# A change to a kernel

A Trainium2 kernel in Tile. Each change is traced through the code before it is run; then its result is given, and at the end why.

## The inputs

From the reference program:

~~~python
D_MODEL = 1024
BATCH = 1
SEQ = 512
DEPTH = 2
HEAD_DIM = 64
N_Q_HEADS = 8
N_KV_HEADS = 2
GQA_GROUP = N_Q_HEADS // N_KV_HEADS
WINDOW = 128
ROPE_THETA = 10000.0
RET_HEADS = 4
RET_QK_DIM = 128
RET_V_DIM = 2 * RET_QK_DIM
RET_CHUNK = 128
RET_THETA = 10000.0
D_FF = 4 * D_MODEL
EPS = 1e-6
ATT_Q = N_Q_HEADS * HEAD_DIM
ATT_KV = N_KV_HEADS * HEAD_DIM
RET_QK = RET_HEADS * RET_QK_DIM
RET_V = RET_HEADS * RET_V_DIM
SPLIT_SIZES = (ATT_Q, ATT_KV, ATT_KV, RET_QK, RET_QK, RET_V, RET_V, D_MODEL, D_MODEL)
W_IN = sum(SPLIT_SIZES)
SPLIT_POINTS = tuple(int(v) for v in np.cumsum(SPLIT_SIZES)[:-1])
GRID_W = 64
CTX_LEN = 256
D_MIX = D_MODEL
D_MLSTM = D_MIX // 2
D_NA = D_MIX - D_MLSTM
H_MLSTM = D_MLSTM // HEAD_DIM
H_NA = D_NA // HEAD_DIM
N_GATE = 4 * H_MLSTM
D_IN = 4 * D_MLSTM + 3 * D_NA + N_GATE
MLSTM_CHUNK = 64
NA_ROWS_MAX = 8
NA_COLS = 16
D_FF_2 = 4 * D_MODEL
N_MOD = 6
ROPE_BASE = 10000.0
F_BIAS_LO = 3.0
F_BIAS_HI = 6.0
_drawn_inputs = setup_inputs
def setup_inputs(seed=0):
    out = dict(first_inputs(seed))
    for name, value in second_inputs(seed + 1).items():
        if name != "x":
            out[name + "_2"] = value
    return out
def setup_inputs(seed=0):
    import zlib
    import numpy as np
    out = dict(_drawn_inputs(seed))
    spreads = {}
    factors = {'sinks': 6.938,
     'norm1_g_2': 5.777,
     'mlstm_norm_g_2': 8.0,
     'rpb_2': 8.0,
     'norm2_g_2': 4.381,
     'final_g_2': 2.844}
    for name, (base, spread) in spreads.items():
        noise = np.random.default_rng([zlib.crc32(name.encode()), seed]).standard_normal(out[name].shape)
        drawn = base * np.exp(spread * noise) if base else spread * noise
        out[name] = jnp.asarray(drawn.astype(out[name].dtype))
    for name, factor in factors.items():
        out[name] = (out[name] * factor).astype(out[name].dtype)
    return out
~~~

## The kernel

This version passes the check below. Parts that the changes do not touch are left out, as marked.

~~~python
import itertools
import numpy as np
import concourse.bass as bass
from concourse import mybir
F32 = mybir.dt.float32
F32R = mybir.dt.float32r
AF = mybir.ActivationFunctionType
ALU = mybir.AluOpType
AX = mybir.AxisListType
PSUM = bass.MemoryType.PSUM
NEG = -1.0e30
EPS = 1e-6
T = 512
D = 1024
KT = 8
NU = 53
FF = 4096
Z_IN = 6912
def host_constants():
    c = {}
    c["c_id"] = np.eye(128, dtype=np.float32)
    pos = np.arange(T, dtype=np.float64)
# ... lines 23 to 30 left out
    ret = np.stack([np.cos(ang), np.sin(ang) * sgn[:, None]], 1)
    c["c_rot"] = np.concatenate([rope, ret], 1).astype(np.float32)
    q = np.arange(128)[:, None]
    k = np.arange(256)[None]
    rel = q + 128 - k
    c["c_band"] = np.where((rel >= 0) & (rel < 128), 0.0, NEG).astype(np.float32)
    lg = np.log(1.0 - 2.0 ** (-5.0 - np.arange(4)))
    j = np.arange(128)[:, None]
    i = np.arange(T)[None]
    d = np.where(i >= j, np.exp(lg[:, None, None] * np.maximum(i - j, 0)[None]), 0.0)
    c["c_dec"] = np.ascontiguousarray((d * 128.0 ** -0.5).transpose(1, 0, 2)).astype(np.float32)
    tok = np.arange(T)
    invf = 10000.0 ** (-np.arange(16) / 16.0)
    ang = np.concatenate([invf[:, None] * (tok // 64)[None], invf[:, None] * (tok % 64)[None]], 0)
    ang = ang[p % 32]
    sgn = np.where((p % 64) < 32, -1.0, 1.0)
    c["c_axial"] = np.stack([np.cos(ang), np.sin(ang) * sgn[:, None]], 1).astype(np.float32)
    s = np.arange(128)[:, None]
    t = np.arange(128)[None]
    c["c_tri"] = np.stack([np.where(t >= s, 0.0, NEG), np.where(t <= s, 0.0, NEG)], 1).astype(np.float32)
    rst = np.ones((64, T))
    rst[:32, 0::128] = 0.0
    rst[32:, 127::128] = 0.0
    c["c_rst"] = rst.astype(np.float32)
    sel = np.zeros((64, 8, 128))
    for pr in range(4):
        for d in range(2):
            for m in range(128):
                sel[32 * d + 2 * pr + m // 64, 2 * pr + d, m] = 1.0
    c["c_sel"] = sel.astype(np.float32)
    qc = (np.arange(128) % 16)[:, None]
    def win(lo, kc):
        return np.where((kc >= lo) & (kc <= lo + 15), 0.0, NEG)
    def patch(c0, w):
        return np.tile(np.arange(c0, c0 + w), 8)[None]
    first = np.maximum(qc, 8)
    last = np.minimum(qc, 8)
    c["c_win"] = np.concatenate([win(first, patch(16, 16)), win(first, patch(8, 8)),
                                 win(qc, patch(0, 16)), win(qc, patch(16, 16)),
                                 win(last, patch(0, 16)), win(last, patch(16, 8))], 1).astype(np.float32)
    return c
def lay_out(a):
    r = np.pad(np.asarray(a), ((0, 0), (0, 0), (0, 0), (8, 8)))
    return np.ascontiguousarray(r[:, :, ::-1, ::-1])
def woven(main, nmain, side, nside):
    j = 0
    for i, _ in enumerate(main):
        while side is not None and j * nmain < (i + 1) * nside:
            j += 1
            if next(side, StopIteration) is StopIteration:
                side = None
        yield
    if side is not None:
        yield from side
def weave(main, nmain, side, nside):
    run(woven(main, nmain, side, nside))
def run(*gens):
    for g in gens:
        for _ in g:
            pass
def staged(n, *stages):
    for i in range(n + len(stages) - 1):
        for d in reversed(range(len(stages))):
            if 0 <= i - d < n:
                stages[d](i - d)
        yield
def chain(*gens):
    for g in gens:
        yield from g
class Net:
    def __init__(self, tc, A, out):
        self.tc = tc
        self.nc = tc.nc
        self.A = A
        self.out = out
        self.n = 0
        self.marks = None
    def mark(self, label):
        if self.marks is not None:
            self.marks.append((self.nc.next_id(), label))
    def nm(self, base):
        self.n += 1
        return f"{base}_{self.n}"
    def pool(self, name, bufs=1, space=None):
        if space is None:
            return self.tc.tile_pool(name=name, bufs=bufs)
        return self.tc.tile_pool(name=name, bufs=bufs, space=space)
    def t(self, pool, shape, dt=F32, tag=None, bufs=None):
        tag = tag or self.nm("t")
        kw = {} if bufs is None else {"bufs": bufs}
        return pool.tile(shape, dt, name=self.nm(tag), tag=tag, **kw)
    def u(self, n=T, dt=F32):
        return self.t(self.up, [128, T], dt, "u")[:, :n]
    def ps(self, tag):
        return self.t(self.pp[tag], [128, 512], F32, tag)
    def packed(self, n):
        while True:
            if n == T:
                yield self.u()
            else:
                two = self.u()
                yield two[:, 0:n]
                yield two[:, n : 2 * n]
    def pair(self, n):
        if n == T:
            return self.u(T, F32R), self.u(T, F32R)
        t = self.u(T, F32R)
        return t[:, 0:n], t[:, n : 2 * n]
    def split(self, src, n=T, into=None):
        nc = self.nc
        hi, lo = into or self.pair(n)
        nc.scalar.activation(hi, src, AF.Copy)
        nc.vector.tensor_tensor(lo, src, hi.bitcast(F32), op=ALU.subtract)
        return hi, lo
    def scaled_split(self, src, g):
        nc = self.nc
        hi, lo = self.pair(T)
        nc.scalar.activation(hi, src, AF.Copy, scale=g)
        nc.vector.scalar_tensor_tensor(lo, src, g, hi.bitcast(F32), op0=ALU.mult, op1=ALU.subtract)
        return hi, lo
    def w_load(self, ap, kt, cols):
        st = self.t(self.wp, [128, 2048], F32, "wst", 2)
        v = st[:, : kt * cols].rearrange("p (k c) -> p k c", k=kt)
        self.nc.sync.dma_start(out=v, in_=ap.rearrange("(k p) c -> p k c", p=128))
        return v
    def w_split(self, v, kt, cols):
        nc = self.nc
        hi = self.t(self.wp, [128, 1024], F32R, "whi", 3)
        lo = self.t(self.wp, [128, 1024], F32R, "wlo", 3)
        h = hi[:, : kt * cols].rearrange("p (k c) -> p k c", k=kt)
        l = lo[:, : kt * cols].rearrange("p (k c) -> p k c", k=kt)
        nc.scalar.activation(h, v, AF.Copy)
        nc.vector.tensor_tensor(l, v, h.bitcast(F32), op=ALU.subtract)
        return h, l
    def w_tiles(self, ap, kt):
        C = ap.shape[1]
        per = 2048 // (kt * 128)
        for c0 in range(0, C, per * 128):
            n = min(per * 128, C - c0)
            v = self.w_load(ap[:, c0 : c0 + n], kt, n)
            for j in range(0, n, 128):
                yield self.w_split(v[:, :, j : j + 128], kt, 128)
    def mm3(self, ps, wh, wl, xh, xl, first, last):
        mm = self.nc.tensor.matmul
        mm(out=ps, lhsT=wh, rhs=xh, start=first, stop=False)
        mm(out=ps, lhsT=wh, rhs=xl, start=False, stop=False)
        mm(out=ps, lhsT=wl, rhs=xh, start=False, stop=last)
    def gemm_t(self, w, xs, n, kt, order=None):
        wh, wl = w
        ps = self.ps("g")[:, :n]
        order = list(order or range(kt))
        for k in order:
            self.mm3(ps, wh[:, k], wl[:, k], xs[k][0], xs[k][1], k == order[0], k == order[-1])
        return ps
    def products(self, ap, xs, n, kt, sink, order=None):
        for i, w in enumerate(self.w_tiles(ap, kt)):
            sink(i, self.gemm_t(w, xs, n, kt, order))
            yield
    def tok_products(self, ap, xs, nb, evac):
        cols = ap.shape[1]
        kper = 1024 // cols
# ... lines 192 to 195 left out
        mm = self.nc.tensor.matmul
        for b in range(nb):
# ... lines 198 to 206 left out
            yield
    def sq_acc(self, acc, src, first, n=T):
        nc = self.nc
        if first:
            nc.scalar.activation(acc, src, AF.Square)
        else:
            s = self.u(n)
            nc.scalar.activation(s, src, AF.Square)
            nc.vector.tensor_tensor(acc, acc, s, op=ALU.add)
    def rstd_cols(self, col, v, n):
        nc = self.nc
        sh = list(col.shape)
        m, s, y = [self.t(self.sp, [128, 16], F32, f"rs{i}", 2)[:, : sh[1]] for i in range(3)]
        nc.vector.tensor_scalar(m, v, 1.0 / n, EPS, op0=ALU.mult, op1=ALU.add)
        nc.scalar.activation(s, m, AF.Sqrt)
        nc.vector.reciprocal(s, s)
        nc.vector.tensor_tensor(y, s, s, op=ALU.mult)
        nc.vector.tensor_tensor(y, y, m, op=ALU.mult)
        nc.vector.tensor_scalar(y, y, -0.5, 1.5, op0=ALU.mult, op1=ALU.add)
        nc.vector.tensor_tensor(col, s, y, op=ALU.mult)
    def tok_sums(self, ps, accs, nb):
        mm = self.nc.tensor.matmul
        for b in range(nb):
            for i, a in enumerate(accs):
                mm(out=ps[:, b : b + 1], lhsT=a[:, b * 128 : (b + 1) * 128], rhs=self.ones[:, 0:1],
                   start=i == 0, stop=i == len(accs) - 1)
    def bcast(self, ps, col, nb):
        for b in range(nb):
            self.nc.tensor.matmul(out=ps[:, b * 128 : (b + 1) * 128],
                                  lhsT=col[:, b : b + 1].broadcast_to([128, 128]),
                                  rhs=self.ident, start=True, stop=True)
    def rms_end(self, acc, square=False, n=T):
        nc = self.nc
        nb = n // 128
# ... lines 241 to 250 left out
        row = self.u(n)
        nc.vector.tensor_copy(row, pb[:, :n])
        return col, row
    def transposes(self, srcs, n):
        for k in range(KT):
            ps = self.ps("g")
            for b in range(n // 128):
                self.nc.tensor.transpose(ps[:, b * 128 : (b + 1) * 128],
                                         srcs[b][k // 4][:, (k % 4) * 128 : (k % 4 + 1) * 128], self.ident)
            yield k, ps[:, :n]
    def load_tokens(self, ap, n):
        srcs = []
        for b in range(n // 128):
            srcs.append([self.u(), self.u()])
            for c in range(2):
                self.nc.sync.dma_start(out=srcs[b][c], in_=ap[b * 128 : (b + 1) * 128, c * T : (c + 1) * T])
        return srcs
    def get_x(self, d, n=T):
        src = self.packed(n)
        xs = []
        for k in range(KT):
            xs.append(next(src))
            self.nc.sync.dma_start(out=xs[k], in_=d[k])
        return xs
    def put_x(self, xs, d):
        for k in range(KT):
            self.nc.sync.dma_start(out=d[k], in_=xs[k])
    def swap_dma(self, dst, src, kind):
        dma = self.nc.sync.dma_start
        if kind == 0:
            for b in range(4):
                dma(out=dst[32 * b : 32 * b + 32], in_=src[32 * (b ^ 1) : 32 * (b ^ 1) + 32])
        else:
            dma(out=dst[0:128:2], in_=src[1:128:2])
            dma(out=dst[1:128:2], in_=src[0:128:2])
    def rotate(self, ps, cos, sin, kind):
        nc = self.nc
        z, zs = self.u(), self.u()
        nc.scalar.activation(z, ps, AF.Copy)
        self.swap_dma(zs, z, kind)
        nc.vector.tensor_tensor(z, z, cos, op=ALU.mult)
        nc.gpsimd.tensor_tensor(zs, zs, sin, op=ALU.mult)
        nc.vector.tensor_tensor(z, z, zs, op=ALU.add)
        return z
    def key_pairs(self, z, p0, n):
        nc = self.nc
        h2, l2 = self.pair(n)
        src = z[p0 : p0 + 64]
        nc.scalar.activation(h2[0:64], src, AF.Copy)
        nc.scalar.activation(h2[64:128], src, AF.Copy)
        same = h2[p0 : p0 + 64].bitcast(F32)
        nc.vector.tensor_tensor(l2[0:64], src, same, op=ALU.subtract)
        nc.vector.tensor_tensor(l2[64:128], src, same, op=ALU.subtract)
        return h2, l2
    def query_stack(self, z, p0, n, perm=None):
        nc = self.nc
        qs = self.u(n, F32R)
        o = 64 - p0
        src = z[p0 : p0 + 64]
        a, b = qs[p0 : p0 + 64], qs[o : o + 64]
        if perm is not None:
            src, a, b = perm(src, False), perm(a, True), perm(b, True)
        nc.scalar.activation(a, src, AF.Copy)
        nc.vector.tensor_tensor(b, src, a.bitcast(F32), op=ALU.subtract)
        return qs
    def consts(self):
        nc, A = self.nc, self.A
        cp = self.cp
        self.ident = self.t(cp, [128, 128])
        nc.sync.dma_start(out=self.ident, in_=A["c_id"])
        self.ones = self.t(cp, [128, 1])
        nc.gpsimd.memset(self.ones, 1.0)
    def attention(self, zq, zk, av, sink8, ao):
        nc = self.nc
        V = nc.vector
        mm = nc.tensor.matmul
        keys, qs, pairs, units = {}, {}, {}, {}
        def prep(p):
            if p % 2 == 0:
                keys[p // 2] = self.key_pairs(zk, 64 * (p // 2), T)
            qs[p] = [self.query_stack(zq[p], 64 * j, T) for j in range(2)]
        def scores(i):
            p, b = divmod(i, 4)
            if i == 0:
                prep(0)
            if b == 0:
                pairs[p] = [self.t(self.bp, [128, 4, 2], F32, tag, 3) for tag in ("mx", "den")]
            if b == 2 and p < 3:
                prep(p + 1)
            kh, kl = keys[p // 2]
            nb = 1 if b == 0 else 2
            nk = 128 * nb
            k0 = (b + 1 - nb) * 128
            S = self.ps("s").rearrange("p (j k) -> p j k", j=2)
            mx, den = pairs[p][:2]
            ss = self.u().rearrange("p (j k) -> p j k", j=2)
            nm = self.t(self.bp, [128, 2], F32, "nm", 3)
            for j in range(2):
                lq = qs[p][j][:, b * 128 : (b + 1) * 128]
                mm(out=S[:, j, :nk], lhsT=lq, rhs=kh[:, k0 : k0 + nk], start=True, stop=False)
                mm(out=S[:, j, :nk], lhsT=lq, rhs=kl[:, k0 : k0 + nk], start=False, stop=True)
            for j in range(2):
                V.tensor_tensor_reduce(ss[:, j, :nk], S[:, j, :nk], self.band[:, 256 - nk :], 1.0,
                                       sink8[:, 2 * p + j : 2 * p + j + 1], ALU.add, ALU.max, mx[:, b, j : j + 1])
            V.tensor_scalar(nm, mx[:, b], -0.125, None, op0=ALU.mult)
            for j in range(2):
                nc.scalar.activation(ss[:, j, :nk], ss[:, j, :nk], AF.Exp, bias=nm[:, j : j + 1], scale=0.125,
                                     accum_out=den[:, b, j : j + 1])
            units[i] = (nb, k0, ss)
        def turn(i):
            nb, k0, ss = units[i]
            pt = self.ps("t")
            for c in range(nb):
                for j in range(2):
                    nc.tensor.transpose(pt[:, (2 * c + j) * 128 : (2 * c + j + 1) * 128],
                                        ss[:, j, c * 128 : (c + 1) * 128], self.ident)
            P = self.u()
            if i % 2 == 0:
                nc.scalar.activation(P[:, : 256 * nb], pt[:, : 256 * nb], AF.Copy)
            else:
                V.tensor_copy(P[:, : 256 * nb], pt[:, : 256 * nb])
            units[i] = (nb, k0, P)
        def values(i):
            p, b = divmod(i, 4)
            nb, k0, P = units[i]
            if b == 0:
                pairs[p].append(self.na_pair())
            po = pairs[p][2]
            g = 64 * (p // 2)
            for j in range(2):
                for c in range(nb):
                    mm(out=po[:, b, j], lhsT=P[:, (2 * c + j) * 128 : (2 * c + j + 1) * 128],
                       rhs=av[:, k0 // 128 + c, g : g + 64], start=c == 0, stop=c == nb - 1)
            if b == 3:
                mx, den, _ = pairs[p]
                V.tensor_tensor(mx, sink8[:, 2 * p : 2 * p + 2].unsqueeze(1).broadcast_to([128, 4, 2]), mx, op=ALU.subtract)
                nc.scalar.activation(mx, mx, AF.Exp, scale=0.125)
                V.tensor_tensor(den, den, mx, op=ALU.add)
                pairs[p] = self.na_norm(po, den, 4)
        def finish(i):
            if i % 4 == 3:
                self.na_finish(pairs[i // 4], 4, None, ao)
# ... lines 393 to 431 left out
    def silu_gate(self, ps, row):
        nc = self.nc
        z, s = self.u(), self.u()
        nc.vector.tensor_tensor(z, ps, row, op=ALU.mult)
        nc.scalar.activation(s, z, AF.Sigmoid)
        nc.gpsimd.tensor_tensor(z, z, s, op=ALU.mult)
        return z
    def sig_gate(self, ps, row):
        nc = self.nc
        z = self.u()
        nc.vector.tensor_tensor(z, ps, row, op=ALU.mult)
        nc.scalar.activation(z, z, AF.Sigmoid)
        return z
    def mlp(self, w1, w2, xs, n, done, parts=4):
        nc = self.nc
        F = FF // parts
        for q in range(parts):
            us = []
            def up(i, ps):
                r = self.u(n)
                nc.scalar.activation(r, ps, AF.Relu)
                nc.vector.tensor_tensor(r, r, ps, op=ALU.mult)
                us.append(self.split(r, n))
            yield from self.products(w1[:, q * F : (q + 1) * F], xs, n, KT, up)
            yield from self.products(w2[q * F : (q + 1) * F, :], us, n, F // 128, lambda m, ps: done(q, m, ps))
# ... lines 457 to 487 left out
    def final_norm(self, xs, acc, hx):
        _, row = self.rms_end(acc)
        yield
        acc = self.u()
        for k in range(KT):
            self.nc.vector.scalar_tensor_tensor(xs[k], xs[k], self.gm[:, 4, k : k + 1], row, op0=ALU.mult, op1=ALU.mult)
            self.sq_acc(acc, xs[k], k == 0)
            yield
        yield from self.modulate(xs, acc, self.mods[0], 0, 0, T, hx)
        self.put_x(xs, self.xd)
# ... lines 498 to 501 left out
        col, row = self.rms_end(acc)
# ... lines 503 to 513 left out
        def projections():
            for h in range(4):
                for o in (768, 1280):
                    yield from self.products(
                        w_in[:, o + 128 * h : o + 128 * h + 128], hs, T, KT,
                        lambda i, ps: qk.append(self.split(self.rotate(ps, rot[:, 2], rot[:, 3], 1))))
                v = self.t(self.bp, [128, 4, 256], F32, "rv", 4)
                vs.append(v)
                yield from self.tok_products(
                    w_in[:, 1792 + 256 * h : 2048 + 256 * h], hs, 4,
                    lambda b, ps: nc.scalar.activation(v[:, b], ps, AF.Copy, scale=col[:, b : b + 1]))
# ... lines 525 to 529 left out
        def ret_gates(h):
            return self.products(w_in[:, 2816 + 256 * h : 3072 + 256 * h], hs, T, KT,
                                 lambda i, ps: gates.append(self.silu_gate(ps, row)))
        def mix_gates(m):
            for o in (3840, 4864):
                yield from self.products(w_in[:, o + 128 * m : o + 128 * m + 256], hs, T, KT,
                                         lambda i, ps: sg.append(self.sig_gate(ps, row)))
        def ret(h):
            return self.retention(h, qk[2 * h], qk[2 * h + 1], vs[h], lambda: gates[2 * h : 2 * h + 2], rt)
# ... lines 539 to 543 left out
        mx = []
# ... lines 545 to 565 left out
        hs = []
        def add_mix(m, ps):
            nc.vector.tensor_tensor(xs[m], xs[m], ps, op=ALU.add)
            hs.append(self.scaled_split(xs[m], gm[:, 2 + l, m : m + 1]))
            self.sq_acc(acc, xs[m], m == 0)
        run(self.products(A["w_out"][l], mx, T, KT, add_mix))
        _, r2 = self.rms_end(acc, square=True)
# ... lines 573 to 575 left out
        def done(q, m, ps):
            t = self.u()
            nc.vector.tensor_tensor(t, ps, r2, op=ALU.mult)
            nc.vector.tensor_tensor(xs[m], xs[m], t, op=ALU.add)
            if q == 3:
                if l == 0:
                    nxt.append(self.scaled_split(xs[m], gm[:, 1, m : m + 1]))
                self.sq_acc(acc2, xs[m], m == 0)
# ... lines 584 to 590 left out
    def store_x(self, xs, dst):
        nc = self.nc
        for b in range(4):
            for c in range(2):
                o = self.u()
                ps = self.ps("g")
                for k in range(4):
                    nc.tensor.transpose(ps[:, k * 128 : (k + 1) * 128], xs[4 * c + k][:, b * 128 : (b + 1) * 128], self.ident)
                nc.vector.tensor_copy(o, ps)
                nc.sync.dma_start(out=dst[b * 128 : (b + 1) * 128, c * T : (c + 1) * T], in_=o)
    def vec_cols(self):
        nc, A = self.nc, self.A
        self.vc = self.t(self.cp, [128, 2, 128])
        rows = self.u()
# ... lines 605 to 657 left out
        _, row = self.rms_end(acc, n=n)
# ... lines 659 to 680 left out
        bias = self.t(self.bp, [128, 1], F32, "gb", 2)
# ... lines 682 to 686 left out
    def gate_rows(self, ps, bias, n, m0, res):
        nc = self.nc
        nch = n // 128
        V = nc.vector
        row = lambda: self.u(n)[0:64]
# ... lines 692 to 698 left out
        nc.scalar.activation(e, e, AF.Exp, scale=-1.0)
        s = row()
        V.tensor_scalar(s, e, 2.0, None, op0=ALU.add)
        V.reciprocal(s, s)
        V.tensor_tensor(s, s, e, op=ALU.mult)
        V.tensor_tensor(e, s, s, op=ALU.mult)
# ... lines 705 to 709 left out
        V.scalar_tensor_tensor(p, p, 1.0, s, op0=ALU.add, op1=ALU.mult)
        V.tensor_scalar(fz, fz, 0.0, None, op0=ALU.min)
# ... lines 712 to 721 left out
        V.tensor_tensor_scan(m[fw], fz[fw], ig[fw], i_fw, op0=ALU.add, op1=ALU.max)
        V.tensor_tensor_scan(m[bw, ::-1], fz[bw, ::-1], ig[bw, ::-1], i_bw, op0=ALU.add, op1=ALU.max)
        V.tensor_tensor_scan(b[fw], rst[fw], fz[fw], 0.0, op0=ALU.mult, op1=ALU.add)
# ... lines 725 to 727 left out
        V.tensor_tensor(a, b, m, op=ALU.subtract)
# ... lines 729 to 745 left out
        V.tensor_tensor(g(tmp), g(a), mb(0), op=ALU.add)
# ... lines 747 to 763 left out
    def gate_cols(self, rows, n):
        nc = self.nc
        V = nc.vector
# ... lines 767 to 785 left out
    def mlstm_states(self, km, vaug, gates, C, n, st):
        nc = self.nc
        V = nc.vector
# ... lines 789 to 822 left out
    def mlstm_out(self, km, qm, vaug, gates, n, st, so, ys):
        nc = self.nc
        V = nc.vector
        dr, cols, _, _ = gates
# ... lines 827 to 830 left out
        def weights(i):
# ... lines 832 to 843 left out
            W = Ws[i] = self.u(n)
            nc.sync.dma_start(out=W, in_=dr[0, r : r + 1, :n].broadcast_to([128, n]))
            nc.gpsimd.tensor_tensor(g(W), g(W), self.tri[:, d].unsqueeze(1).broadcast_to([128, nch, 128]), op=ALU.add)
            for c in range(nch):
                cs = slice(128 * c, 128 * c + 128)
                nc.scalar.activation(W[:, cs], W[:, cs], AF.Exp, bias=cols[:, c, 0, d, h : h + 1])
        def scores(i):
            p, j, d = i // 4, i // 2 % 2, i % 2
            p0 = 64 * j
            if d == 0:
                S = Ss[i] = self.ps("s")
                for c in range(nch):
                    cs = slice(128 * c, 128 * c + 128)
                    nc.tensor.matmul(out=S[:, cs], lhsT=km[p][p0 : p0 + 64, cs], rhs=qm[p][p0 : p0 + 64, cs], start=True, stop=True)
            V.scalar_tensor_tensor(Ws[i], Ss[i - d][:, :n], 0.125, Ws[i], op0=ALU.mult, op1=ALU.mult)
        def outs(i):
            p, j, d = i // 4, i // 2 % 2, i % 2
            h, p0 = 2 * p + j, 64 * j
            W = Ws.pop(i)
            o = self.ps("t")[:, : 65 * nch].rearrange("p (c e) -> p c e", e=65)
            for c in range(nch):
                cs = slice(128 * c, 128 * c + 128)
                nc.tensor.matmul(out=o[:, c], lhsT=W[:, cs], rhs=vaug[:, c, h], start=True, stop=False)
                nc.tensor.matmul(out=o[:, c], lhsT=qw[p][d][p0 : p0 + 64, cs], rhs=St[p0 : p0 + 64, p, d, c], start=False, stop=True)
            den = self.t(self.bp, [128, 4], F32, "mden", 3)[:, :nch]
            V.scalar_tensor_tensor(den, o[:, :, 64], -1.0, cols[:, 0:nch, 3, d, h], op0=ALU.mult, op1=ALU.max)
# ... lines 870 to 874 left out
            H = Hs[p].rearrange("p (c j e) -> p c j e", j=2, e=64)
            dst = H[:, :, j]
            if d == 0:
                V.tensor_tensor(dst, o[:, :, 0:64], rb, op=ALU.mult)
            else:
                tv = self.u(n)[:, : 64 * nch].rearrange("p (c e) -> p c e", e=64)
                V.tensor_tensor(tv, o[:, :, 0:64], rb, op=ALU.mult)
                V.tensor_tensor(dst, dst, tv, op=ALU.add)
            if i % 4 == 3:
                self.head_norm(Hs[p], p, so, n)
        def turn(i):
            if i % 4 != 3:
                return
            ps = self.ps("t")
            for c in range(nch):
                nc.tensor.transpose(ps[:, 128 * c : 128 * c + 128], Hs[i // 4][:, 128 * c : 128 * c + 128], self.ident)
            ys.append(self.split(ps[:, :n], n))
        return staged(16, weights, lambda i: None, scores, outs, lambda i: None, turn)
    def head_norm(self, H, p, so, n):
        nc = self.nc
        V = nc.vector
        nch = n // 128
        nh = 2 * nch
        hv = H.rearrange("p (h e) -> p h e", e=64)
        wide = lambda ap: ap.unsqueeze(2).broadcast_to([128, nh, 64])
        mu, var, rs = [self.t(self.bp, [128, 8], F32, tag, 2)[:, :nh] for tag in ("mu", "var", "hrs")]
        V.tensor_reduce(mu, hv, axis=AX.X, op=ALU.add)
        V.tensor_scalar(mu, mu, -1.0 / 64, None, op0=ALU.mult)
        V.tensor_tensor(hv, hv, wide(mu), op=ALU.add)
        sq = self.u(n)
        nc.scalar.activation(sq, H, AF.Square)
        V.tensor_reduce(var, sq.rearrange("p (h e) -> p h e", e=64), axis=AX.X, op=ALU.add)
        for c in range(nch):
            cs = slice(128 * c, 128 * c + 128)
            nc.gpsimd.tensor_tensor(H[:, cs], H[:, cs], so[c][:, 128 * p : 128 * p + 128], op=ALU.mult)
        self.rstd_cols(rs, var, 64)
        V.tensor_tensor(hv, hv, wide(rs), op=ALU.mult)
    def out_gate(self, w, hs, n, l, so):
        nc = self.nc
        mg = self.u()
        nc.sync.dma_start(out=mg, in_=self.A["mlstm_norm_g_2"][l].unsqueeze(0).broadcast_to([128, T]))
        so += [self.u() for _ in range(n // 128)]
        for c0 in range(0, T, 256):
            yield from self.tok_products(
                w[:, 1536 + c0 : 1792 + c0], hs, n // 128,
                lambda b, ps: nc.scalar.activation(so[b][:, c0 : c0 + 256], ps, AF.Sigmoid))
        for b in range(n // 128):
            nc.gpsimd.tensor_tensor(so[b], so[b], mg, op=ALU.mult)
    def proj(self, w, hs, n, res, scale=1.0):
        src = self.packed(n)
        def sink(i, ps):
            res.append(next(src))
            self.nc.scalar.activation(res[-1], ps, AF.Copy, scale=scale)
        return self.products(w, hs, n, KT, sink)
    def v_aug(self, w, hs, n, st):
        nc = self.nc
        nch = n // 128
        va = st["va"] = self.t(self.bp, [128, 4, 8, 65], F32, "va", 1)[:, :nch]
        nc.gpsimd.memset(va[:, :, :, 64:65], 1.0)
        for c0 in range(0, T, 256):
            yield from self.tok_products(
                w[:, c0 : c0 + 256], hs, nch,
                lambda b, ps: nc.scalar.activation(va[:, b, c0 // 64 : c0 // 64 + 4, 0:64],
                                                   ps.rearrange("p (h e) -> p h e", e=64), AF.Copy))
    def na_pair(self, tag="o"):
        return self.ps(tag).rearrange("p (b j e) -> p b j e", j=2, e=64)
    def na_norm(self, po, den, nb):
        V = self.nc.vector
        V.reciprocal(den[:, 0:nb], den[:, 0:nb])
        ot = self.u(128 * nb)
        V.tensor_tensor(ot.rearrange("p (b e) -> p b e", e=64), po[:, 0:nb].rearrange("p b j e -> p (b j) e"),
                        den[:, 0:nb].rearrange("p b j -> p (b j)").unsqueeze(2).broadcast_to([128, 2 * nb, 64]), op=ALU.mult)
        return ot
    def na_finish(self, ot, nb, perm, ys):
        nc = self.nc
        n = 128 * nb
        pt = self.ps("t")
        for b in range(nb):
            nc.tensor.transpose(pt[:, 128 * b : 128 * b + 128], ot[:, 128 * b : 128 * b + 128], self.ident)
        hi, lo = self.pair(n)
        src = pt[:, :n]
        a, b_, s = (hi, lo, src) if perm is None else (perm(hi, False), perm(lo, False), perm(src, True))
        nc.scalar.activation(a, s, AF.Copy)
        nc.vector.tensor_tensor(b_, s, a.bitcast(F32), op=ALU.subtract)
        ys.append((hi, lo))
    def na_ctx(self, zq, zk, vc, ys):
        nc = self.nc
        mm = nc.tensor.matmul
        heads, pairs, units = {}, {}, {}
        def prep(h):
            heads[h] = (self.key_pairs(zk[h // 2], 64 * (h % 2), 256), self.query_stack(zq[h // 2], 64 * (h % 2), 256))
        def scores(i):
            h, b = divmod(i, 2)
            if i == 0:
                prep(0)
            if b == 0 and h < 7:
                prep(h + 1)
            if i % 4 == 0:
                pairs[h // 2] = [self.t(self.bp, [128, 4, 2], F32, "nden", 3)]
            (kh, kl), qs = heads[h]
            S = self.ps("s")[:, 0:256]
            lq = qs[:, 128 * b : 128 * b + 128]
            mm(out=S, lhsT=lq, rhs=kh, start=True, stop=False)
            mm(out=S, lhsT=lq, rhs=kl, start=False, stop=True)
            mx = self.t(self.bp, [128, 2], F32, "nmx", 3)[:, 0:1]
            nc.vector.tensor_reduce(mx, S, axis=AX.X, op=ALU.max)
            nc.vector.tensor_scalar(mx, mx, -1.0, None, op0=ALU.mult)
            P = units[i] = self.u(256)
            nc.scalar.activation(P, S, AF.Exp, bias=mx, accum_out=pairs[h // 2][0][:, b, h % 2 : h % 2 + 1])
        def turn(i):
            P = units[i]
            pt = self.ps("t")
            for c in range(2):
                nc.tensor.transpose(pt[:, 128 * c : 128 * c + 128], P[:, 128 * c : 128 * c + 128], self.ident)
            PT = units[i] = self.u(256)
            nc.vector.tensor_copy(PT, pt[:, 0:256])
        def values(i):
            h, b = divmod(i, 2)
            p, j = h // 2, h % 2
            PT = units.pop(i)
            if i % 4 == 0:
                pairs[p].append(self.na_pair())
            den, po = pairs[p]
            for c in range(2):
                mm(out=po[:, b, j], lhsT=PT[:, 128 * c : 128 * c + 128], rhs=vc[c][:, 64 * h : 64 * h + 64],
                   start=c == 0, stop=c == 1)
            if i % 4 == 3:
                pairs[p] = self.na_norm(po, den, 2)
        def finish(i):
            if i % 4 == 3:
                self.na_finish(pairs[i // 4], 2, None, ys)
        return staged(16, scores, turn, values, finish)
    def bias_table(self, l, h):
        nc = self.nc
        raw = self.t(self.bp, [128, 8, 32], F32, "braw", 2)
        rp = self.A["rpb_pad"]
        for qr in range(8):
            off = rp[l, h, qr, 0:1].offset
            src = bass.AP(rp.tensor, off, [[1, 16], [47, 8], [1, 32]])
            nc.sync.dma_start(out=raw[16 * qr : 16 * qr + 16], in_=src)
        tb = self.t(self.bp, [128, 640], F32, "btab", 2)
        rv = raw[:, ::-1, ::-1]
        o = 0
        for c0, w in ((16, 16), (8, 8), (0, 16), (16, 16), (0, 16), (16, 8)):
            d = lambda ap: ap[:, o : o + 8 * w].rearrange("p (r c) -> p r c", r=8)
            nc.gpsimd.tensor_tensor(d(tb), rv[:, :, c0 : c0 + w], d(self.win), op=ALU.add)
            o += 8 * w
        return tb
    def na_x(self, l, zq, zk, V, zkc, vc, ys):
        nc = self.nc
        mm = nc.tensor.matmul
        grid = lambda ap: ap.rearrange("p (r c) -> p r c", c=64)
        def perm(ap, out):
            if out:
                return ap.rearrange("p (b r c) -> p r b c", b=4, r=8)
            return ap.rearrange("p (r b c) -> p r b c", r=8, b=4)
        blocks = [(0, [(0, 8, 16), (3, 0, 8)]), (192, [(0, 8, 16), (1, 24, 16)]),
                  (192, [(1, 24, 16), (2, 40, 16)]), (448, [(2, 40, 16), (3, 56, 8)])]
        heads, pairs, units = {}, {}, {}
        def prep(h):
            p, p0 = h // 2, 64 * (h % 2)
            heads[h] = (self.key_pairs(zk[p], p0, T), self.key_pairs(zkc[p], p0, 256),
                        self.query_stack(zq[p], p0, T, perm), self.bias_table(l, h))
        def scores(i):
            h, b = divmod(i, 4)
            o, pieces = blocks[b]
            if i == 0:
                prep(0)
            if b == 1 and h < 7:
                prep(h + 1)
            if i % 8 == 0:
                pairs[h // 2] = [self.t(self.bp, [128, 4, 2], F32, "nden", 3)]
            (kh, kl), (ch, cl), qs, tb = heads[h]
            S = self.ps("s")
            lq = qs[:, 128 * b : 128 * b + 128]
            mm(out=S[:, 0:256], lhsT=lq, rhs=ch, start=True, stop=False)
            mm(out=S[:, 0:256], lhsT=lq, rhs=cl, start=False, stop=True)
            mx = self.t(self.bp, [128, 2], F32, "nmx", 3)
            nc.vector.tensor_reduce(mx[:, 0:1], S[:, 0:256], axis=AX.X, op=ALU.max)
            c1 = 256 + 8 * sum(w for _, _, w in pieces)
            if c1 == 512:
                c0 = pieces[0][1]
                view = lambda ap: grid(ap)[:, :, c0 : c0 + 32].rearrange("p r (j c) -> p j r c", j=2)
                mm(out=S[:, 256:512], lhsT=lq, rhs=view(kh), start=True, stop=False)
                mm(out=S[:, 256:512], lhsT=lq, rhs=view(kl), start=False, stop=True)
            else:
                q0 = 256
                for (_, c0, w) in pieces:
                    out = S[:, q0 : q0 + 8 * w]
                    mm(out=out, lhsT=lq, rhs=grid(kh)[:, :, c0 : c0 + w], start=True, stop=False)
                    mm(out=out, lhsT=lq, rhs=grid(kl)[:, :, c0 : c0 + w], start=False, stop=True)
                    q0 += 8 * w
            nc.vector.tensor_tensor_reduce(S[:, 256:c1], S[:, 256:c1], tb[:, o : o + c1 - 256], 1.0, mx[:, 0:1],
                                           ALU.add, ALU.max, mx[:, 1:2])
            nc.vector.tensor_scalar(mx[:, 1:2], mx[:, 1:2], -1.0, None, op0=ALU.mult)
            P = units[i] = self.u()
            nc.scalar.activation(P[:, :c1], S[:, :c1], AF.Exp, bias=mx[:, 1:2], accum_out=pairs[h // 2][0][:, b, h % 2 : h % 2 + 1])
        def rows(b):
            return (slice(0, 64), slice(0, 128), slice(0, 128), slice(64, 128))[b]
        def turn(i):
            b = i % 4
            P = units[i]
            ks = rows(b)
            pt = self.ps("t")
            for c in range(3):
                nc.tensor.transpose(pt[:, 128 * c : 128 * c + 128], P[:, 128 * c : 128 * c + 128], self.ident)
            PT = units[i] = self.u()
            if b in (1, 2):
                nc.tensor.transpose(pt[:, 384:512], P[:, 384:512], self.ident)
            else:
                mm(out=pt[ks, 384:512], lhsT=P[:, 384:448], rhs=self.ident, start=True, stop=True)
            nc.scalar.activation(PT[:, 0:192], pt[:, 0:192], AF.Copy)
            nc.vector.tensor_copy(PT[:, 192:384], pt[:, 192:384])
            nc.vector.tensor_copy(PT[ks, 384:512], pt[ks, 384:512])
        def values(i):
            h, b = divmod(i, 4)
            p = h // 2
            PT = units.pop(i)
            if i % 8 == 0:
                pairs[p].append(self.na_pair())
            den, po = pairs[p]
            out = po[:, b, h % 2]
            hs = slice(64 * h, 64 * h + 64)
            ks = rows(b)
            (v0, _, _), (v1, _, _) = blocks[b][1]
            mm(out=out, lhsT=PT[:, 0:128], rhs=vc[0][:, hs], start=True, stop=False)
            mm(out=out, lhsT=PT[:, 128:256], rhs=vc[1][:, hs], start=False, stop=False)
            mm(out=out, lhsT=PT[:, 256:384], rhs=V[v0][:, hs], start=False, stop=False)
            mm(out=out, lhsT=PT[ks, 384:512], rhs=V[v1][ks, hs], start=False, stop=True)
            if i % 8 == 7:
                pairs[p] = self.na_norm(po, den, 4)
        def finish(i):
            if i % 8 == 7:
                self.na_finish(pairs[i // 8], 4, perm, ys)
        return staged(32, scores, turn, values, finish)
    def na_values(self, w, hs, V):
        nc = self.nc
        zs = []
        def sink(i, ps):
            z = self.u()
            g = ps.rearrange("p (r c) -> p r c", c=64)
            nc.scalar.activation(z[:, 0:384].rearrange("p (b r c) -> p r b c", b=3, r=8),
                                 g[:, :, 8:56].rearrange("p r (b c) -> p r b c", c=16), AF.Copy)
            nc.vector.tensor_copy(z[:, 384:448].rearrange("p (r c) -> p r c", r=8), g[:, :, 0:8])
            nc.vector.tensor_copy(z[:, 448:512].rearrange("p (r c) -> p r c", r=8), g[:, :, 56:64])
            zs.append(z)
        yield from self.products(w, hs, T, KT, sink)
        for b in range(4):
            ps = self.ps("t")
            for i in range(4):
                nc.tensor.transpose(ps[:, 128 * i : 128 * i + 128], zs[i][:, 128 * b : 128 * b + 128], self.ident)
            V.append(self.u())
            nc.scalar.activation(V[b], ps, AF.Copy)
    def tok_values(self, w, hs, v):
        nc = self.nc
        v += [self.u() for _ in range(2)]
        for c0 in range(0, T, 256):
            yield from self.tok_products(w[:, c0 : c0 + 256], hs, 2,
                                         lambda b, ps: nc.scalar.activation(v[b][:, c0 : c0 + 256], ps, AF.Copy))
    def na_proj(self, l, hs, n, s, need_out=True):
        w = self.A["w_in_2"][l]
        s["k"], s["v"], s["q"] = [], [], []
        yield from self.proj(w[:, 2560:3072], hs, n, s["k"])
        if n == T:
            yield from self.na_values(w[:, 3072:3584], hs, s["v"])
        else:
            yield from self.tok_values(w[:, 3072:3584], hs, s["v"])
        if need_out:
            yield from self.proj(w[:, 2048:2560], hs, n, s["q"], 0.125)
    def ml_proj(self, l, hs, n, s, m0, need_out=True):
        nc, A = self.nc, self.A
        w = A["w_in_2"][l]
        gw, bias = self.gate_weights(w, l)
        ps = self.gemm_t(gw, hs, n, KT)
        rows = []
        gates = self.gate_rows(ps, bias, n, m0, rows)
        next(gates)
        yield
        if n == T:
            rope = [self.u(), self.u()]
            for i in range(2):
                nc.sync.dma_start(out=rope[i], in_=A["c_axial"][:, i])
        for nm, c0 in (("km", 512), ("qm", 0)):
            s[nm] = []
            if nm == "qm" and not need_out:
                continue
            if n == T:
                g = self.products(w[:, c0 : c0 + 512], hs, n, KT,
                                  lambda i, ps: s[nm].append(self.rotate(ps, rope[0], rope[1], 0)))
            else:
                g = self.proj(w[:, c0 : c0 + 512], hs, n, s[nm])
            if nm == "km":
                yield from woven(chain(g, self.v_aug(w[:, 1024:1536], hs, n, s)), 3, gates, 3)
                s["gates"] = self.gate_cols(rows, n)
            else:
                yield from g
    def ml_run(self, s, n, st, so=None, ys=None):
        m0C = st.get("C")
        yield from self.mlstm_states(s["km"], s["va"], s["gates"], m0C, n, st)
        if ys is not None:
            yield from self.mlstm_out(s["km"], s["qm"], s["va"], s["gates"], n, st, so, ys)
    def mix_out(self, l, xs, ys, mod, c, n):
        V = self.nc.vector
        acc = self.u(n)
        def add(m, ps):
            V.scalar_tensor_tensor(xs[m], ps, mod[:, 16 + m, c : c + 1], xs[m], op0=ALU.mult, op1=ALU.add)
            self.sq_acc(acc, xs[m], m == 0, n)
        return acc, self.products(self.A["w_out_2"][l], ys, n, KT, add, [4, 5, 6, 7, 0, 1, 2, 3])
    def mlp2(self, l, xs, hs, mod, c, n, acc, parts):
        V = self.nc.vector
        def done(q, m, ps):
            V.scalar_tensor_tensor(xs[m], ps, mod[:, 40 + m, c : c + 1], xs[m], op0=ALU.mult, op1=ALU.add)
            if q == parts - 1:
                self.sq_acc(acc, xs[m], m == 0, n)
        return self.mlp(self.A["w_mlp1_2"][l], self.A["w_mlp2_2"][l], hs, n, done, parts)
    def ctx_start(self):
        nc = self.nc
        self.cacc = self.u(256)
        src = self.packed(256)
        xc = []
        for k, ps in self.transposes(self.load_tokens(self.A["ctx_2"][0], 256), 256):
            xc.append(next(src))
            nc.vector.tensor_copy(xc[k], ps)
            self.sq_acc(self.cacc, xc[k], k == 0, 256)
        yield
        self.put_x(xc, self.cd)
        self.hc = []
        yield from self.modulate(xc, self.cacc, self.mods[0], 0, 1, 256, self.hc)
    def second_block(self, xs, acc):
        C = 256
        with self.pool("b2") as self.bp:
            self.tri = self.const_load("c_tri", [128, 2, 128])
            self.win = self.const_load("c_win", [128, 640])
            mods = self.mods
            hc = self.hc
            sc, stc, sx = {}, {}, {}
            ym, yn, so = [], [], []
            w = self.A["w_in_2"]
            self.mark("ctxna0")
            hx = []
            weave(self.na_proj(0, hc, C, sc), 12, self.final_norm(xs, acc, hx), 18)
            weave(chain(self.ml_proj(0, hc, C, sc, None), self.out_gate(w[0], hc, C, 0, so)), 17,
                  self.na_ctx(sc["q"], sc["k"], sc["v"], yn), 19)
            self.mark("xna0")
            weave(self.na_proj(0, hx, T, sx), 12, self.ml_run(sc, C, stc, so, ym), 25)
            xc = self.get_x(self.cd, C)
            cacc, g = self.mix_out(0, xc, ym + yn, mods[0], 1, C)
            run(g)
# ... lines 1223 to 1242 left out
            hx = []
            weave(chain(self.na_proj(1, hc, C, sc, False), self.ml_proj(1, hc, C, sc, None, False)), 8,
                  self.modulate(xs, xacc, mods[1], 0, 0, T, hx), 9)
            self.put_x(xs, self.xd)
# ... lines 1247 to 1261 left out
            for k in range(KT):
                self.nc.vector.scalar_tensor_tensor(xs[k], xs[k], self.vc[:, 1, 16 + k : 17 + k], row,
                                                    op0=ALU.mult, op1=ALU.mult)
            self.store_x(xs, self.out[0])
    def mix_in(self, l, ys):
        xs = self.get_x(self.xd)
        acc, g = self.mix_out(l, xs, ys, self.mods[l], 0, T)
        run(g)
        hx = []
        return xs, hx, self.modulate(xs, acc, self.mods[l], 1, 0, T, hx)
    def const_load(self, nm, sh):
        t = self.t(self.bp, sh)
        self.nc.sync.dma_start(out=t, in_=self.A[nm])
        return t
    def build(self):
        P = self.pool
        with P("cc") as self.cp, P("ww") as self.wp, P("hh") as self.hp, P("ss") as self.sp, P("uu", NU) as self.up, \
                P("dd", 1, bass.MemoryType.DRAM) as self.dp, \
                P("pg", 3, PSUM) as pg, P("ps", 2, PSUM) as ps, P("pt", 2, PSUM) as pt, P("po", 1, PSUM) as po:
            self.pp = {"g": pg, "s": ps, "t": pt, "o": po}
            self.xd = [self.t(self.dp, [128, T]) for _ in range(KT)]
            self.cd = [self.t(self.dp, [128, 256]) for _ in range(KT)]
            self.second_block(*self.first_block())
def kernel(**inputs):
# ... lines 1286 to 1293 left out
    for name, a in given.items():
        arrays[f"in_{name}"] = a
        aps[name] = nc.dram_tensor(f"in_{name}", a.shape, mybir.dt.from_np(a.dtype), kind="ExternalInput").ap()
    out = nc.dram_tensor("out_0", (1, T, D), F32, kind="ExternalOutput").ap()
# ... lines 1298 to 1302 left out
~~~

## The check

Each version is built for the chip and then run in the instruction-level simulator with its race detector on. The run must end, and the outputs must be finite and agree with the reference within bounds. A version can fail by a data race, a semaphore race, a deadlock, NaN or inf, wrong values, a read of memory that it has not written, or a refusal by the build. The simulator fills memory that was never written with NaN and refuses most reads of bytes that still belong to an earlier tile. Tile gives a tile its slot at its first write; tiles of one tag take their slots in the order in which the code first writes them, while other ready work may be reordered; a deadlock over slots is found when the kernel is built.

## Change 1, to the kernel above

~~~diff
--- before.py
+++ after.py
@@ -889,7 +889,7 @@
             for c in range(nch):
                 nc.tensor.transpose(ps[:, 128 * c : 128 * c + 128], Hs[i // 4][:, 128 * c : 128 * c + 128], self.ident)
             ys.append(self.split(ps[:, :n], n))
-        return staged(16, weights, lambda i: None, scores, outs, lambda i: None, turn)
+        return staged(16, weights, lambda i: None, scores, lambda i: None, outs, lambda i: None, lambda i: None, turn)
     def head_norm(self, H, p, so, n):
         nc = self.nc
         V = nc.vector
@@ -1098,15 +1098,15 @@
             ks = rows(b)
             (v0, _, _), (v1, _, _) = blocks[b][1]
             mm(out=out, lhsT=PT[:, 0:128], rhs=vc[0][:, hs], start=True, stop=False)
+            mm(out=out, lhsT=PT[ks, 384:512], rhs=V[v1][ks, hs], start=False, stop=False)
             mm(out=out, lhsT=PT[:, 128:256], rhs=vc[1][:, hs], start=False, stop=False)
-            mm(out=out, lhsT=PT[:, 256:384], rhs=V[v0][:, hs], start=False, stop=False)
-            mm(out=out, lhsT=PT[ks, 384:512], rhs=V[v1][ks, hs], start=False, stop=True)
+            mm(out=out, lhsT=PT[:, 256:384], rhs=V[v0][:, hs], start=False, stop=True)
             if i % 8 == 7:
                 pairs[p] = self.na_norm(po, den, 4)
         def finish(i):
             if i % 8 == 7:
                 self.na_finish(pairs[i // 8], 4, perm, ys)
-        return staged(32, scores, turn, values, finish)
+        return staged(32, scores, lambda i: None, turn, lambda i: None, values, finish)
     def na_values(self, w, hs, V):
         nc = self.nc
         zs = []
~~~

### Trace

1. Hunk 1 alters `mlstm_out`'s `staged` list: `weights` stays at depth 0 and `scores` at 2, `outs` moves from 3 to 4, `turn` from 5 to 7. It touches W and H tiles (pool "uu", tag "u", `NU` = 53), PSUM tags "s" and "t" (2 slots each), and "mden". Hunk 2 moves the `PT[ks, 384:512]` matmul in `na_x.values` from fourth to second and the stop to the `PT[:, 256:384]` matmul; it touches PSUM tag "o". Hunk 3 moves `turn` from depth 1 to 2, `values` from 2 to 4, `finish` from 3 to 5; it touches "u", "s", "t", "o", "nden", "nmx".

2. Hunk 1 by hand. `staged` runs the deepest stage first. Trip 0: `weights(0)`. Trip 4: `outs(0)`, `scores(2)`, `weights(4)`. Trip 7: `turn(0)` returns at once, `outs(3)`, `scores(5)`, `weights(7)`. Last trip is 16+8-2 = 22: `turn(15)`. `outs(15)` is at trip 19, so `Hs[3]` and its `head_norm` precede `turn(15)`. No index is read before it is set: `Ws[i]` is set at trip i, used at i+2, popped at i+4.

3. Does "s" run short? `Ss[i]` is written at even i and read by `scores(i)` and `scores(i+1)`, both in the unmoved stage. Old and new alike need at most the current tile and its predecessor. Closed by `Ss[i - d][:, :n]`.

4. Does "t" run short? The `o` tile in `outs` is written and read within one call, and the `ps` of `turn` is consumed by `self.split(ps[:, :n], n)` in the same call. No "t" tile spans stages. "mden" also begins and is last visibly used inside `outs`; lines 870 to 874 are left out.

5. H lifetime: `Hs[p]` is filled from trip 4p+4 to 4p+7 and read by `turn` at 4p+10. `Hs[p+1]` starts at 4p+8 and `Hs[p+2]` at 4p+12. Two live, as before (old: 4p+3 to 4p+8, next at 4p+7). W: at `weights(i)`, `outs(i-4)` has already popped, leaving i-3 to i, four tiles; old: `outs(i-3)` popped, leaving three. Thus one more "u" slot.

6. Hunk 3 by hand. Trip 2: `turn(0)`, `scores(2)`. Trip 4: `values(0)`, `turn(2)`, `scores(4)`. Trip 12 with i=7: `finish(7)` follows `values(7)` at trip 11. Last trip 36: `finish(31)`. `units[i]` holds P until `turn` replaces it, then PT until `values` pops it. P live after `scores`: two, was one. PT live after `turn`: two, was one. So two more "u" slots.

7. "nden" has 3 slots: allocated at trip 8p, last read by `na_norm` at 8p+11, next allocation at 8p+8. Two live. `pairs[p].append(self.na_pair())` happens at `values(8p)`, before `values(8p+7)` uses it. The single "o" slot is opened and drained by `values(8p+7)` before `values(8p+8)`, both in one stage. `finish(8p+7)` sees `pairs[p]` already replaced by `ot`.

8. Does the reordered group keep its sum? The first matmul still has `start=True`; the three others have `start=False`, and the stop flag has no observable effect by the Trainium skill's PSUM page. Columns `po[:, b, j]` get the same four products. `PT[ks, 384:512]` is written by the last copy in `turn`, two trips earlier.

9. Row tiles: the K=64 matmul (b=0 rows 0–63, b=3 rows 64–127) now sits between K=128 matmuls into the same bank. The PSUM page forbids different row tiles writing one bank together; does that bite? Both neighbours occupy all four row groups, sharing rows with it, and matmuls complete in program order by the TensorE page. No disjoint row tiles become adjacent.

10. Trip counts: ctx `ml_run` yields two more than its 25 in `weave`; the surplus is run by `if side is not None: yield from side`. Nothing is dropped.

11. Slots of "u": during the ctx `ml_run` weave, `hx` holds 16, sx grows to 12, sc k and v hold 4, yn 4, `so` 2, plus W, H, ym, packed km/qm and temporaries, around 50. The weaves in lines 1223 to 1242 and the tiles of `mlstm_states` are left out, so the total cannot be formed. One or two more slots may matter.

12. Weighing: order, banks and values all close. The riskiest new access is the longer hold of P, PT and W in "u"; `Ws.pop(i)` and `units.pop(i)` bound the growth at one and two slots. A slot deadlock is the only remaining failure, possible but unshown. The forecast is a pass.

Verdict before the run: it passes the check (chance of passing: 64 in 100).

### Result

The version failed with a data race.

~~~text
PsumBankConflict: PSUM bank conflict (core 0): PE WRITE(o_2954_16106) and the earlier PE WRITE(o_2954_16106) both use PSUM bank 7, partitions 0-31, and nothing orders them: the earlier instruction is PE instruction #9741 and engine PE is only synchronized with PE instructions through #9736. PSUM collision: two Tensor Engine matmuls from different row tiles (stationary operands at SBUF partitions 64 and 0, tiling mode 64x128) write the same PSUM bank quadrant (partitions 0-127 and 0-127) without ordering. The PE array runs different row tiles of one tiling mode concurrently; on trn2 this is NRT error 1004 (PSUM_COLLISION) at 4 or more fp32 columns per matmul and silently wrong sums at 1-2 columns.
Prior Instruction I-16276 :  PE Matmult wait:S[DVE_49]>=1740 out=[dt.float32@o_2954_16106_set+384:[[512, 128], [1, 64]]] in=[dt.float32@u_2706_14737_set+32896:[[512, 64], [1, 64]], dt.float32@u_2968_16179_set+33152:[[512, 64], [1, 128]]] start_tensor_calc=False stop_tensor_calc=False tile_size=(64, 128) tile_position=(64, 0) 
Current Instruction I-16328 :  PE Matmult wait:S[DVE_49]>=1747 out=[dt.float32@o_2954_16106_set+64:[[512, 128], [1, 64]]] in=[dt.float32@u_2706_14737_set+192:[[512, 64], [1, 64]], dt.float32@u_2980_16259_set+384:[[512, 64], [1, 128]]] start_tensor_calc=False stop_tensor_calc=False tile_size=(64, 128) tile_position=(0, 0) 
~~~

## Why change 1 failed

Another version passed the same check. Against the failing version (the hunks that bear on the fault; 3 others are left out):

~~~diff
--- before.py
+++ after.py
@@ -65,9 +65,10 @@
         return np.tile(np.arange(c0, c0 + w), 8)[None]
     first = np.maximum(qc, 8)
     last = np.minimum(qc, 8)
-    c["c_win"] = np.concatenate([win(first, patch(16, 16)), win(first, patch(8, 8)),
+    none = np.full((128, 64), NEG)
+    c["c_win"] = np.concatenate([win(first, patch(16, 16)), win(first, patch(8, 8)), none,
                                  win(qc, patch(0, 16)), win(qc, patch(16, 16)),
-                                 win(last, patch(0, 16)), win(last, patch(16, 8))], 1).astype(np.float32)
+                                 win(last, patch(0, 16)), none, win(last, patch(16, 8))], 1).astype(np.float32)
     return c
 def lay_out(a):
     r = np.pad(np.asarray(a), ((0, 0), (0, 0), (0, 0), (8, 8)))
@@ -1028,8 +1029,13 @@
             if out:
                 return ap.rearrange("p (b r c) -> p r b c", b=4, r=8)
             return ap.rearrange("p (r b c) -> p r b c", r=8, b=4)
-        blocks = [(0, [(0, 8, 16), (3, 0, 8)]), (192, [(0, 8, 16), (1, 24, 16)]),
-                  (192, [(1, 24, 16), (2, 40, 16)]), (448, [(2, 40, 16), (3, 56, 8)])]
+        def patch(ap, v0, v1):
+            ap = grid(ap)
+            if v1 < 3:
+                return [(256, ap[:, :, 16 * v0 + 8 : 16 * v0 + 40].rearrange("p r (j c) -> p j r c", j=2))]
+            outer = bass.AP(ap.tensor, ap.offset, [ap.ap[0], [56, 2], [64, 8], [1, 8]])
+            return [(128, ap[:, :, 16 * v0 + 8 : 16 * v0 + 24]), (128, outer)]
+        blocks = [(0, 0, 3), (256, 0, 1), (256, 1, 2), (512, 2, 3)]
         heads, pairs, units = {}, {}, {}
         def prep(h):
             p, p0 = h // 2, 64 * (h % 2)
@@ -1051,41 +1057,24 @@
             mm(out=S[:, 0:256], lhsT=lq, rhs=cl, start=False, stop=True)
             mx = self.t(self.bp, [128, 2], F32, "nmx", 3)
             nc.vector.tensor_reduce(mx[:, 0:1], S[:, 0:256], axis=AX.X, op=ALU.max)
-            c1 = 256 + 8 * sum(w for _, _, w in pieces)
-            if c1 == 512:
-                c0 = pieces[0][1]
-                view = lambda ap: grid(ap)[:, :, c0 : c0 + 32].rearrange("p r (j c) -> p j r c", j=2)
-                mm(out=S[:, 256:512], lhsT=lq, rhs=view(kh), start=True, stop=False)
-                mm(out=S[:, 256:512], lhsT=lq, rhs=view(kl), start=False, stop=True)
-            else:
-                q0 = 256
-                for (_, c0, w) in pieces:
-                    out = S[:, q0 : q0 + 8 * w]
-                    mm(out=out, lhsT=lq, rhs=grid(kh)[:, :, c0 : c0 + w], start=True, stop=False)
-                    mm(out=out, lhsT=lq, rhs=grid(kl)[:, :, c0 : c0 + w], start=False, stop=True)
-                    q0 += 8 * w
-            nc.vector.tensor_tensor_reduce(S[:, 256:c1], S[:, 256:c1], tb[:, o : o + c1 - 256], 1.0, mx[:, 0:1],
+            c = 256
+            for (n, hi), (_, lo) in zip(patch(kh, v0, v1), patch(kl, v0, v1)):
+                mm(out=S[:, c : c + n], lhsT=lq, rhs=hi, start=True, stop=False)
+                mm(out=S[:, c : c + n], lhsT=lq, rhs=lo, start=False, stop=True)
+                c += n
+            nc.vector.tensor_tensor_reduce(S[:, 256:512], S[:, 256:512], tb[:, o : o + 256], 1.0, mx[:, 0:1],
                                            ALU.add, ALU.max, mx[:, 1:2])
             nc.vector.tensor_scalar(mx[:, 1:2], mx[:, 1:2], -1.0, None, op0=ALU.mult)
             P = units[i] = self.u()
-            nc.scalar.activation(P[:, :c1], S[:, :c1], AF.Exp, bias=mx[:, 1:2], accum_out=pairs[h // 2][0][:, b, h % 2 : h % 2 + 1])
-        def rows(b):
-            return (slice(0, 64), slice(0, 128), slice(0, 128), slice(64, 128))[b]
+            nc.scalar.activation(P, S, AF.Exp, bias=mx[:, 1:2], accum_out=pairs[h // 2][0][:, b, h % 2 : h % 2 + 1])
         def turn(i):
-            b = i % 4
             P = units[i]
-            ks = rows(b)
             pt = self.ps("t")
-            for c in range(3):
+            for c in range(4):
                 nc.tensor.transpose(pt[:, 128 * c : 128 * c + 128], P[:, 128 * c : 128 * c + 128], self.ident)
             PT = units[i] = self.u()
-            if b in (1, 2):
-                nc.tensor.transpose(pt[:, 384:512], P[:, 384:512], self.ident)
-            else:
-                mm(out=pt[ks, 384:512], lhsT=P[:, 384:448], rhs=self.ident, start=True, stop=True)
-            nc.scalar.activation(PT[:, 0:192], pt[:, 0:192], AF.Copy)
-            nc.vector.tensor_copy(PT[:, 192:384], pt[:, 192:384])
-            nc.vector.tensor_copy(PT[ks, 384:512], pt[ks, 384:512])
+            nc.scalar.activation(PT[:, 0:224], pt[:, 0:224], AF.Copy)
+            nc.vector.tensor_copy(PT[:, 224:512], pt[:, 224:512])
         def values(i):
             h, b = divmod(i, 4)
             p = h // 2
@@ -1095,12 +1084,9 @@
             den, po = pairs[p]
             out = po[:, b, h % 2]
             hs = slice(64 * h, 64 * h + 64)
-            ks = rows(b)
-            (v0, _, _), (v1, _, _) = blocks[b][1]
-            mm(out=out, lhsT=PT[:, 0:128], rhs=vc[0][:, hs], start=True, stop=False)
-            mm(out=out, lhsT=PT[ks, 384:512], rhs=V[v1][ks, hs], start=False, stop=False)
-            mm(out=out, lhsT=PT[:, 128:256], rhs=vc[1][:, hs], start=False, stop=False)
-            mm(out=out, lhsT=PT[:, 256:384], rhs=V[v0][:, hs], start=False, stop=True)
+            _, v0, v1 = blocks[b]
+            for c, v in enumerate((vc[0], vc[1], V[v0], V[v1])):
+                mm(out=out, lhsT=PT[:, 128 * c : 128 * c + 128], rhs=v[:, hs], start=c == 0, stop=c == 3)
             if i % 8 == 7:
                 pairs[p] = self.na_norm(po, den, 4)
         def finish(i):
~~~

The reported offsets name the pair. `o_2954…+384` is `po[:, 3, 0]` with `V` column 128, so h=2, b=3, i=11. `+64` is `po[:, 0, 1]` with `V` column 192, so h=3, b=0, i=12. Both are `mm(out=out, lhsT=PT[ks, 384:512], rhs=V[v1][ks, hs], …)`: `ks` is 64:128, then 0:64, so two row tiles write one bank.

In the passing kernel, trip 13 issued `values(11)` and then `turn(12)`. `values(12)` waited for VectorE's copy of transposes queued behind `values(11)`, so that wait covered it.

With the new stages `turn(12)` runs on trip 14 and `values(11)` on trip 15. The copy awaited by `values(12)` on trip 16 now precedes `values(11)`: synchronized through #9736, while the earlier write is #9741. Moving the short matmul within the group is likely irrelevant.

The repair's `values` loop gives every product all 128 partitions, so no 64-row tile remains among them. The `outer` key view, four full transposes and `none` masking make the padded rows contribute zero. This cures the fault while the deep stages stay.

The rule comes from the message and the PSUM page. Chip harm is unclear: three full-height matmuls into the same bank, besides the TensorE work of `turn(13)` and `scores(15)`, lie between the pair in code order.

The trace in hindsight. Step 9 went wrong. It met the right rule and the right matmul, then closed with "No disjoint row tiles become adjacent", assuming that full-height matmuls in between, and completion in program order, count as ordering. The PSUM page leaves synchronization between row tiles to software, so the question was which wait orders `values(11)` before `values(12)`.

Step 6 had the stage depths needed: `turn` at 2 and `values` at 4 put `turn(12)` one trip before `values(11)`, where the old depths 1 and 2 put it in the same trip, after it. Step 9 examined neighbours inside one group and never followed b=3 of an even head to b=0 of the next, which share one "o" tile through `if i % 8 == 0`.

Step 12's claims that order and banks close, and that a slot deadlock is the only remaining failure, are therefore false. That deadlock did not occur: this version built and ran, and the passing version keeps the same stage depths in `na_x`.

To carry over. When pipeline stages are spread apart, recheck TensorE writes from different row tiles into one PSUM bank: find the wait that follows the earlier write, since a wait on another engine's copy may cover only TensorE work queued up to that copy's input.
